# A change to a kernel

A Trainium2 kernel in Tile. Each change is traced through the code before it is run; then its result is given, and at the end why.

## The inputs

From the reference program:

~~~python
D_MODEL = 2048
BATCH = 1
SEQ = 256
DEPTH = 1
GDN_HEADS = 8
GDN_HEAD_DIM = 128
GDN_WIDTH = GDN_HEADS * GDN_HEAD_DIM
GDN_CONV = 4
GDN_CHUNK = 64
MOBA_HEADS = 8
MOBA_HEAD_DIM = 128
MOBA_WIDTH = MOBA_HEADS * MOBA_HEAD_DIM
MOBA_BLOCK = 256
MOBA_TOPK = 3
MOBA_Q_CHUNK = 16
REL_BUCKETS = 32
REL_MAX_DIST = 2048
D_FF = ((8 * D_MODEL // 3 + 255) // 256) * 256
PROJ_SPLITS = (GDN_WIDTH,) * 4 + (GDN_HEADS,) * 2 + (MOBA_WIDTH,) * 3 + (D_MODEL,) * 2
D_PROJ = sum(PROJ_SPLITS)
RMS_EPS = 1e-6
NEG_INF = -1e30
DEPTH_2 = 2
N_A = DEPTH_2 // 2
N_B = DEPTH_2 - N_A
A_QK_DIM = 128
A_V_DIM = 2 * A_QK_DIM
A_HEADS = D_MODEL // A_V_DIM
A_WIDTH = A_HEADS * A_V_DIM
B_HEAD_DIM = 128
B_HEADS = D_MODEL // B_HEAD_DIM
B_WIDTH = B_HEADS * B_HEAD_DIM
BLOCK = 128
NEG = -1e30
EPS = 1e-5
DN_ALPHA = (2.0 * DEPTH_2) ** 0.25
DN_BETA = (8.0 * DEPTH_2) ** -0.25
_drawn_inputs = setup_inputs
def setup_inputs(seed=0):
    out = dict(first_inputs(seed))
    for name, value in second_inputs(seed + 1).items():
        if name != "x":
            out[name + "_2"] = value
    return out
def setup_inputs(seed=0):
    import zlib
    import numpy as np
    out = dict(_drawn_inputs(seed))
    spreads = {}
    factors = {'q_norm_w': 4.722,
     'k_norm_w': 4.987,
     'b_mod_2': 5.634,
     'a_lam_q2_2': 2.698,
     'a_lam_k2_2': 8.0,
     'a_subln_g_2': 8.0,
     'kv_b_mod_2': 8.0}
    for name, (base, spread) in spreads.items():
        noise = np.random.default_rng([zlib.crc32(name.encode()), seed]).standard_normal(out[name].shape)
        drawn = base * np.exp(spread * noise) if base else spread * noise
        out[name] = __import__('jax').numpy.asarray(drawn.astype(out[name].dtype))
    for name, factor in factors.items():
        out[name] = (out[name] * factor).astype(out[name].dtype)
    return out
~~~

## The kernel

This version passes the check below. Parts that the changes do not touch are left out, as marked.

~~~python
from contextlib import ExitStack
import numpy as np
import concourse.bass as bass
import concourse.tile as tile
from concourse import mybir
from concourse._compat import with_exitstack
import concourse._compat as _compat
def _quiet(msg, *args, **kwargs):
    pass
_compat.warn_once_per_call_stack = _quiet
_compat.log.warn_once_per_call_stack = _quiet
bass.log.warn_once_per_call_stack = _quiet
# ... lines 13 to 15 left out
OP = mybir.AluOpType
# ... lines 17 to 19 left out
P = 128
D = 2048
KT = 16
# ... lines 23 to 25 left out
CH = 64
# ... lines 27 to 38 left out
CST = {}
# ... lines 40 to 46 left out
def shape_constants():
# ... lines 48 to 62 left out
    out["flip"] = r + c == 127
# ... lines 64 to 68 left out
    return [np.concatenate([np.asarray(out[n], np.float32) for n, _ in l], axis=1) for l in (CONSTS, MASKS)]
# ... lines 70 to 81 left out
class Task:
    def __init__(self, gen):
        self.gen = gen
        self.done = False
# ... lines 86 to 92 stand in the diff
    def __init__(self, w, n, blocks, lhs, done, needs=None, before=None):
        self.w, self.n, self.blocks, self.lhs, self.done = w, n, blocks, lhs, done
        self.needs = needs or {}
        self.before = before
# ... lines 97 to 100 left out
def fl(x):
    return x.rearrange("p a b -> p (a b)")
def v8(t):
    return t.rearrange("p t h d -> p (t h) d")
class Kernel:
    def __init__(self, ctx, tc, a, dbg=None):
        self.ctx, self.tc, self.nc, self.a = ctx, tc, tc.nc, a
        self.dbg = dbg or {}
# ... lines 109 to 115 stand in the diff
        if name in self.dbg:
            self.nc.gpsimd.dma_start(self.dbg[name], ap)
    def col(self, name, i=0, n=1):
        o = COL[name][0] + i
        return self.cols[:, o:o + n]
    def cst(self, name):
        lo, hi = CST[name]
        return (self.masks if any(n == name for n, _ in MASKS) else self.consts)[:, lo:hi]
    def m8(self, name):
        return self.cst(name)[:, None, :].to_broadcast([P, 8, P])
    def bank(self):
        return self.bgp.tile([P, 512], F32, name="bg", tag="bg")
    def tr(self, out, in_):
        self.nc.tensor.transpose(out, in_, self.cst("ident"))
    def mm(self, out, lhsT, rhs, start=True, stop=True):
        self.nc.tensor.matmul(out, lhsT, rhs, start=start, stop=stop)
    def spawn(self, gen, urgent=False):
        t = Task(gen)
        (self.urgent if urgent else self.tasks).append(t)
        return t
    def bg_step(self, n=1):
        for t in list(self.urgent):
# ... lines 138 to 147 stand in the diff
            self.bg_step(1)
            n += 1
            assert n < 10000, "a task waits for what never comes"
    def drain(self, tasks):
        self.until(lambda: all(t.done for t in tasks))
    def rsqrt(self, out, ss, scale, eps):
        self.nc.scalar.activation(out, ss, AF.Sqrt, bias=eps, scale=scale)
        self.nc.vector.reciprocal(out, out)
    def parts(self, hi, lo, src, scale=None):
        nc = self.nc
        if scale is None:
            nc.scalar.activation(hi, src, AF.Copy)
            nc.vector.tensor_tensor(lo, src, hi.bitcast(F32), op=OP.subtract)
        else:
            nc.scalar.activation(hi, src, AF.Copy, scale=scale)
            nc.vector.scalar_tensor_tensor(lo, src, scale, hi.bitcast(F32), op0=OP.mult, op1=OP.subtract)
# ... lines 164 to 180 left out
    def transposed(self, src, dst, scale=None):
        for i in range(2):
            ps = self.bank()
            for h in range(4):
                self.tr(ps[:, h * P:(h + 1) * P], src[:, i, h])
            o = dst[:, :, i * P:(i + 1) * P]
            if scale is None:
                self.nc.scalar.activation(o, r3(ps), AF.Copy)
            else:
                self.nc.scalar.activation(o, r3(ps), AF.Copy, scale=scale)
    def to_lhs(self, src, i, hi, lo, k0, scale=None, scales=None):
        ps = self.bank()
        for j in range(4):
            self.tr(ps[:, j * P:(j + 1) * P], src[:, j * P:(j + 1) * P])
        sl = slice(i * P, (i + 1) * P)
# ... lines 196 to 201 left out
        ps = self.bank()
# ... lines 203 to 211 left out
        sl = slice(i * P, (i + 1) * P)
        self.parts(hi[:, k0:k0 + 4, sl], lo[:, k0:k0 + 4, sl], r3(tmp))
    AHEAD, LOOK = 2, 2
    def run(self, groups):
# ... lines 216 to 218 left out
        raws, his, ps = {}, {}, {}
# ... lines 220 to 225 left out
        def split(p):
            i, h = pieces[p]
            src = raws[i][:, 2 * h:2 * h + 2, :]
            hi = self.whi.tile([P, 2, 512], F32R, name="whi")
            lo = self.wlo.tile([P, 2, 512], F32R, name="wlo")
            nc.scalar.activation(hi, src, AF.Copy)
            nc.vector.tensor_tensor(lo, src, hi.bitcast(F32), op=OP.subtract)
            his[p] = (hi, lo)
            if h:
                del raws[i]
        for p, (i, h) in enumerate(pieces):
            g, b = blocks[i]
            start = h == 0 and b == g.blocks[0]
            while n_dma < min(len(blocks), i + 1 + self.AHEAD):
# ... lines 240 to 244 left out
            while n_split < min(len(pieces), p + 1 + self.LOOK):
# ... lines 246 to 250 left out
                ps = [self.mmp.tile([P, 512], F32, name=f"mm{t}", tag="mm") for t in range(2)]
            hi, lo = his.pop(p)
            for kk in range(2):
                xh, xl = g.lhs(4 * b + 2 * h + kk)
                first = start and kk == 0
                last = b == g.blocks[-1] and h == 1 and kk == 1
                for t in range(2):
                    sl = slice(t * P, (t + 1) * P)
                    self.mm(ps[t], xh[:, sl], hi[:, kk], first, False)
                    self.mm(ps[t], xh[:, sl], lo[:, kk], False, False)
                    self.mm(ps[t], xl[:, sl], hi[:, kk], False, last)
# ... lines 262 to 292 stand in the diff
            for j in range(4):
                self.mm(ps[:, j:j + 1], acc[:, j * P:(j + 1) * P], self.cst("ones")[:, 0:1])
            self.nc.vector.tensor_scalar(out, ps[:, 0:4], add, None, op0=OP.add)
        return fin
    def mod_row(self, out):
        def fin(acc):
            ps = self.bank()
            self.mm(ps, self.cst("ones"), acc)
# ... lines 301 to 308 stand in the diff
        self.wraw = self.pool("wraw", bufs=3)
        self.whi = self.pool("whi", bufs=4)
        self.wlo = self.pool("wlo", bufs=4)
        self.mmp = self.pool("mmp", bufs=4, space=PSUM)
        self.bgp = self.pool("bgp", bufs=4, space=PSUM)
        self.drp = self.pool("drp", space=DRAM)
# ... lines 315 to 317 left out
        self.eps6 = base.tile([P, 1], F32, name="eps6")
        nc.vector.memset(self.eps6, 1e-6)
        self.eps5 = base.tile([P, 1], F32, name="eps5")
        nc.vector.memset(self.eps5, 1e-5)
        self.st = base.tile([P, 64], F32, name="st")
        self.A0 = [base.tile([P, KT, 256], F32R, name=n) for n in ("A0h", "A0l")]
        self.cact = base.tile([P, KT], F32, name="cact")
# ... lines 325 to 331 left out
        for p in (self.drp, self.bgp, self.mmp, self.wlo, self.whi, self.wraw, self.base):
            p.release()
    def lhs0(self, kt):
        return self.A0[0][:, kt], self.A0[1][:, kt]
    def phase1(self):
        nc, a, st = self.nc, self.a, self.st
        w = a["w_in"]
        pb = self.pool("pb")
# ... lines 340 to 390 stand in the diff
        nc.vector.tensor_scalar(qnc, self.col("qn"), P ** -0.5, None, op0=OP.mult)
# ... lines 392 to 397 stand in the diff
                    need = 9 if which == "v" else 1
                    self.until(lambda: mo["stage"][0] >= need)
                t = p1.tile([P, 2, 4, P], F32, name="mo" + which, tag={"q": "Kd", "k": "QTd", "v": "AT"}[which])
                mo[which, hg] = t
                for i in range(2):
                    nc.scalar.activation(t[:, i].rearrange("p h d -> p (h d)"), ps[i], AF.Copy,
                                         scale=rs[:, i:i + 1])
                if which == "v":
                    mo["task", hg] = self.spawn(moba(hg))
# ... lines 407 to 412 stand in the diff
                nc.scalar.activation(sq, v8(x), AF.Square)
                nc.vector.tensor_reduce(f[:, 8 * i:8 * i + 8], sq, axis=AX.X, op=OP.add)
            yield
            self.rsqrt(f, f, 1.0 / P, self.eps6)
# ... lines 417 to 419 left out
            QT = p1.tile([P, 4, 256], F32, name="moQT", tag="tC")
            KT_ = p1.tile([P, 4, 256], F32, name="moKT", tag="tD")
            self.transposed(q, QT, qnc)
            yield
            self.transposed(k, KT_, self.col("kn"))
            mo["stage"][hg] = 1
            yield
            s = p1.tile([P, 4, 384], F32, name="mos", tag="rv")
            for h in range(4):
                ps = self.bank()
                self.mm(ps[:, 0:P], QT[:, h, 0:P], KT_[:, h, 0:P])
                self.mm(ps[:, P:384], QT[:, h, P:256], KT_[:, h, :])
                nc.vector.tensor_tensor(s[:, h, 0:P], ps[:, 0:P], bias[:, 4 * hg + h, P:256], op=OP.add)
                nc.vector.tensor_tensor(s[:, h, P:384], ps[:, P:384], bias[:, 4 * hg + h, :], op=OP.add)
                if h % 2:
                    yield
            nm = p1.tile([P, 8], F32, name="monm", tag="monm")
# ... lines 437 to 439 left out
            sm = p1.tile([P, 8], F32, name="mosm", tag="mosm")
            for h in range(4):
                for i, sl in enumerate((slice(0, P), slice(P, 384))):
                    n = 4 * i + h
                    nc.scalar.activation(s[:, h, sl], s[:, h, sl], AF.Exp, bias=nm[:, n:n + 1],
                                         accum_out=sm[:, n:n + 1])
# ... lines 446 to 448 left out
            pT = p1.tile([P, 4, 384], F32, name="mopT", tag="rw")
# ... lines 450 to 515 left out
        def conv_done(which, hg):
            def f(ps):
                prev = {"k": ("q", hg), "v": ("k", hg), "q": ("v", hg - 1)}[which]
                if prev in gd:
                    self.until(lambda: gd["conv", prev].done)
                if hg == 1:
                    self.until(lambda: gd["stage"][0] >= 1)
                raw = pa.tile([P, 2, 4, P], F32, name="craw", tag="craw")
                for i in range(2):
                    nc.scalar.activation(raw[:, i].rearrange("p h d -> p (h d)"), ps[i], AF.Copy,
                                         scale=rs[:, i:i + 1])
                gd["conv", (which, hg)] = self.spawn(conv(which, hg, raw))
                gd[which, hg] = None
                if which == "v":
                    gd["task", hg] = self.spawn(gdn(hg))
            return f
        def conv(which, hg, raw):
            up = pa.tile([P, 4, 260], F32, name="up", tag="up")
            nc.vector.memset(up[:, :, 0:4], 0.0)
            self.transposed(raw, up[:, :, 4:260])
            yield
            acc = pa.tile([P, 4, 256], F32, name="c" + which, tag="c" + which)
            w0 = {"q": 0, "k": 8, "v": 16}[which] + 4 * hg
            for h in range(4):
                wc = lambda j: cw[:, w0 + h, j:j + 1]
                nc.vector.tensor_scalar(acc[:, h], up[:, h, 1:257], wc(0), None, op0=OP.mult)
                for j in range(1, 4):
                    nc.vector.scalar_tensor_tensor(acc[:, h], up[:, h, 1 + j:257 + j], wc(j), acc[:, h],
# ... lines 544 to 547 left out
            nc.scalar.activation(th, acc, AF.Tanh)
            nc.vector.scalar_tensor_tensor(acc, th, 1.0, acc, op0=OP.add, op1=OP.mult)
            gd[which, hg] = acc
            if hg == 0:
                self.dump("c" + which, acc)
            yield
        def gdn(hg):
# ... lines 555 to 561 stand in the diff
            QT, KTr, VT = (gd[x, hg] for x in "qkv")
            beta, g, Gc, bg, kd = (sm[x] for x in ("beta", "g", "G", "bg", "kd"))
            t4 = lambda name, tag: p1.tile([P, 2, 4, P], F32, name=name, tag=tag)
            sq = [p1.tile([P, 4, 256], F32, name=f"gsq{i}", tag="t" + "AB"[i]) for i in range(2)]
            nc.scalar.activation(sq[0], QT, AF.Square)
            nc.scalar.activation(sq[1], KTr, AF.Square)
            ps = self.bank()
            for x in range(2):
                for i in range(2):
                    for h in range(4):
                        n = 8 * x + 4 * i + h
                        self.mm(ps[:, n:n + 1], sq[x][:, h, i * P:(i + 1) * P], self.cst("ones")[:, 0:1])
            rqk = p1.tile([P, 4, 4], F32, name="rqk", tag="rqk")
            self.rsqrt(fl(rqk), ps[:, 0:16], 1.0, self.eps6)
            rq = p1.tile([P, 2, 4], F32, name="rq", tag="rq")
# ... lines 577 to 579 left out
            for src, dst, sc in ((KTr, Kn, rqk[:, 2:4]), (VT, rv, beta[:, :, hs])):
                for i in range(2):
                    ps = self.bank()
# ... lines 583 to 586 left out
            KTn = p1.tile([P, 4, 256], F32, name="KTn", tag="tE")
# ... lines 588 to 593 left out
            dl, da, eg = t4("dl", "tA"), t4("da", "tB"), t4("eg", "tC")
            for i in range(2):
                ps = self.bank()
                for h in range(4):
                    self.mm(ps[:, h * P:(h + 1) * P], g[:, i, 4 * hg + h:4 * hg + h + 1].to_broadcast([P, P]),
                            self.cst("mtri"))
# ... lines 600 to 670 left out
            for c in range(4):
                i, r0 = c // 2, CH * (c % 2)
                rr = slice(r0, r0 + CH)
# ... lines 674 to 701 left out
            sq = t4("gosq", "tD")
# ... lines 703 to 798 left out
        def open_sq():
# ... lines 800 to 802 left out
            self.sq = pr["sq"].tile([P, 512], F32, name="sq")
        def wo_done(n):
            def f(ps):
# ... lines 806 to 808 left out
                for i in range(2):
                    nc.vector.tensor_tensor(self.h[:, i, sl], self.h[:, i, sl], ps[i], op=OP.add)
                    nc.scalar.activation(self.sq, self.h[:, i, sl], AF.Square,
                                         accum_out=ssf[:, 4 * i + n:4 * i + n + 1])
                self.ut[n] = self.spawn(ugen(n), urgent=True)
            return f
        def ugen(n):
            yield
            for i in range(2):
                self.to_lhs(self.h[:, i, 512 * n:512 * n + 512], i, self.A0[0], self.A0[1], 4 * n,
                            scales=[self.col("norm_ffn", 4 * n + j) for j in range(4)])
                yield
        for n in range(4):
            G.append(Group(a["w_out"], n, range(4), lambda kt: (pr["mix"][0][:, kt], pr["mix"][1][:, kt]), wo_done(n),
# ... lines 823 to 826 left out
    def small_mm(self, ps, wh, wl):
        for i in range(2):
            o = ps[:, 16 * i:16 * i + 16]
            sl = slice(i * P, (i + 1) * P)
            for kt in range(KT):
                xh, xl = self.lhs0(kt)
                self.mm(o, xh[:, sl], wh[:, kt], kt == 0, False)
                self.mm(o, xh[:, sl], wl[:, kt], False, False)
                self.mm(o, xl[:, sl], wh[:, kt], False, kt == KT - 1)
    def phase_ffn(self):
        nc, a, st, G = self.nc, self.a, self.st, self.groups
        f = {}
        r2, r2h, r2q, ss = (st[:, 16 + 2 * j:18 + 2 * j] for j in range(4))
        m = self.mods
        def open_ffn():
            nc.vector.tensor_reduce(ss, self.ssf.rearrange("p (a b) -> p a b", a=2), axis=AX.X, op=OP.add)
            self.rsqrt(r2, ss, 1.0 / D, self.eps6)
            nc.vector.tensor_scalar(r2h, r2, 0.5, None, op0=OP.mult)
            nc.vector.tensor_tensor(r2q, r2, r2h, op=OP.mult)
# ... lines 846 to 852 stand in the diff
            for l, base in ((0, 0), (2, 2), (1, 4)):
                wt, bt, off = (wk, bk, 0) if l == 2 else (wm, bm, 12 * l)
                for n in range(8 if l == 2 else 12):
                    b = bt[:, 512 * (off + n):512 * (off + n) + 512]
# ... lines 857 to 865 stand in the diff
            def fn(ps):
                t = f["pool"].tile([P, 2, 512], F32, name="fg", tag="fg", bufs=2)
                for i in range(2):
                    nc.scalar.activation(t[:, i], ps[i], AF.Tanh, scale=r2h[:, i:i + 1])
# ... lines 870 to 872 left out
        def u_done(n):
            def fn(ps):
                t = gt[n]
                for i in range(2):
                    nc.vector.scalar_tensor_tensor(t[:, i], ps[i], r2q[:, i:i + 1], t[:, i], op0=OP.mult, op1=OP.mult)
# ... lines 878 to 884 stand in the diff
                self.to_lhs(t[:, i], i, hi, lo, 0)
            yield
        def lhs_h(kt):
            hi, lo = hid[kt // 4]
            return hi[:, kt % 4], lo[:, kt % 4]
        def d_done(n, last):
            def fn(ps):
# ... lines 892 to 894 left out
                if last:
                    if n == 0:
                        self.mod_until(24)
                    self.xt[n] = self.spawn(xgen(n), urgent=True)
                if n == 3 and not last:
                    self.dump("h_half", self.h)
            return fn
        def xgen(n):
            yield
            for i in range(2):
                self.modulated(self.h[:, i, 512 * n:512 * n + 512], i, 4 * n, m[:, 0], m[:, 1], *self.A0)
                yield
        self.xt = {}
        for part in (range(0, 6), range(6, 11)):
            for n in part:
                G.append(Group(a["w_fg"], n, range(4), self.lhs0, g_done(n), before=open_ffn if n == 0 else None,
                               needs={b: (lambda b=b: self.ut[b]) for b in range(4)} if n == 0 else None))
                G.append(Group(a["w_fu"], n, range(4), self.lhs0, u_done(n)))
            for n in range(4):
                G.append(Group(a["w_fd"], n, part, lhs_h, d_done(n, part[0] > 0),
                               needs={b: (lambda b=b: ht[b]) for b in part} if n == 0 else None))
        self.f = f
    def phase_a(self):
        nc, a, st, G = self.nc, self.a, self.st, self.groups
        w = a["a_w_in"]
        o = self.ax = {}
        raw, g, at = {}, {}, {}
        slope = [2.0 ** -(h + 1) for h in range(8)]
        def open_a():
            self.f["pool"].release()
            self.dump("x1", self.h)
            o["yp"] = self.pool("ay")
            o["y"] = [o["yp"].tile([P, KT, 256], F32R, name=n) for n in ("AYh", "AYl")]
            o["pool"] = self.pool("at")
            pr = o["pool"].tile([P, 2], F32, name="lampr")
            lam = self.col("lam", 0, 4)
            nc.vector.tensor_tensor(pr, lam[:, 0:4:2], lam[:, 1:4:2], op=OP.mult)
            ps = self.bank()
            self.mm(ps[:, 0:2], self.cst("ones"), pr)
            nc.scalar.activation(pr, ps[:, 0:2], AF.Exp)
            nl = o["nlam"] = o["pool"].tile([P, 1], F32, name="nlam")
            nc.vector.scalar_tensor_tensor(nl, pr[:, 0:1], 0.8 - 0.6, pr[:, 1:2], op0=OP.add, op1=OP.subtract)
            nc.vector.tensor_scalar(nl, nl, -1.0, None, op0=OP.mult)
            sc = o["sub"] = o["pool"].tile([P, 2], F32, name="sub")
# ... lines 939 to 969 stand in the diff
            oo = p.tile([P, 2, 512], F32, name="ao", tag="ao")
            dist = self.cst("dist")
            sm, nm = (p.tile([P, 4], F32, name="a" + n, tag="a" + n) for n in ("sm", "nm"))
            segs = (slice(0, P), slice(P, 384))
            for hh in range(2):
                s = p.tile([P, 2, 384], F32, name="as", tag="as")
                sl = -slope[2 * j + hh]
                for c in range(2):
                    hc = 2 * hh + c
                    ps = self.bank()
                    self.mm(ps[:, 0:P], QT[:, hc, 0:P], KT_[:, hc, 0:P])
                    self.mm(ps[:, P:384], QT[:, hc, P:256], KT_[:, hc, :])
# ... lines 982 to 988 left out
                for c in range(2):
                    for i in range(2):
                        n = 2 * i + c
                        nc.scalar.activation(s[:, c, segs[i]], s[:, c, segs[i]], AF.Exp, bias=nm[:, n:n + 1],
                                             accum_out=sm[:, n:n + 1])
# ... lines 994 to 1003 left out
                ps = self.bank()
                for n in range(3):
                    self.tr(ps[:, n * P:(n + 1) * P], s[:, 0, n * P:(n + 1) * P])
                nc.scalar.activation(pT, ps[:, 0:384], AF.Copy)
                yield
                ps = self.bank()
                vv = lambda i: v[:, i, 2 * hh:2 * hh + 2].rearrange("p h d -> p (h d)")
                self.mm(ps[:, 0:256], pT[:, 0:P], vv(0))
                self.mm(ps[:, 256:512], pT[:, P:256], vv(0), True, False)
                self.mm(ps[:, 256:512], pT[:, 256:384], vv(1), False, True)
# ... lines 1014 to 1020 stand in the diff
            self.rsqrt(f, f, 1.0 / 256, self.eps5)
            o4 = oo.rearrange("p t (h d) -> p (t h) d", h=2)
            nc.vector.tensor_tensor(o4, o4, bc(f, 256), op=OP.mult)
# ... lines 1024 to 1030 stand in the diff
                self.to_lhs(oo[:, i], i, o["y"][0], o["y"][1], 4 * j, scales=[o["sub"][:, n % 2:n % 2 + 1] for n in range(4)])
            yield
# ... lines 1033 to 1040 stand in the diff
            first = False
        def y_done(n):
            def f(ps):
                if n == 0:
                    self.mod_until(20)
                    self.drain([at[j] for j in range(4)])
                    o["pool"].release()
                    o["bn"] = self.modp.tile([P, 2, 4, 6], F32, name="bn")
                sl = slice(512 * n, 512 * n + 512)
                for i in range(2):
                    t = self.modp.tile([P, 512], F32, name="mtmp", tag="mtmp", bufs=2)
                    nc.vector.tensor_tensor(t, ps[i], self.grow[0][:, sl], op=OP.mult)
# ... lines 1053 to 1056 left out
        for n in range(4):
            G.append(Group(a["a_w_out"], n, range(4), lambda kt: (o["y"][0][:, kt], o["y"][1][:, kt]), y_done(n),
                           needs={b: (lambda b=b: at[b]) for b in range(4)} if n == 0 else None))
    def norm_rows(self, i, out):
        nc, st = self.nc, self.st
        mv, rstd = st[:, 32 + 4 * i:34 + 4 * i], st[:, 34 + 4 * i:35 + 4 * i]
        nc.vector.bn_aggr(mv, self.ax["bn"][:, i])
        self.rsqrt(rstd, mv[:, 1:2], 1.0, self.eps5)
        nc.vector.tensor_scalar(out, self.h[:, i], mv[:, 0:1], rstd, op0=OP.subtract, op1=OP.mult)
    def phase_b(self):
        nc, a, st, G = self.nc, self.a, self.st, self.groups
        o = self.bx = {}
# ... lines 1069 to 1076 stand in the diff
            o["Y"] = [o["p2"].tile([P, 8, 256], F32R, name=n) for n in ("BYh", "BYl")]
            o["pool"] = self.pool("bt")
            lg, lb = self.col("lng0", 0, 16), self.col("lnb0", 0, 16)
            for x, (sh, sc) in enumerate(((2, 3), (4, 5))):
# ... lines 1081 to 1085 left out
            for n in range(4):
                lt[n] = self.spawn(kvgen(n), urgent=True)
        def kvgen(n):
            for i in range(2):
                ps = self.bank()
                for j in range(4):
                    kt = 4 * n + j
                    self.tr(ps[:, j * P:(j + 1) * P], self.h[:, i, kt * P:(kt + 1) * P])
                self.mod_parts(ps, i, 4 * n, m[:, 6], m[:, 7], *self.A0)
            yield
        def hgen():
# ... lines 1097 to 1100 left out
            for n in range(4):
                sl = slice(512 * n, 512 * n + 512)
                gr, br = (o["pool"].tile([P, 512], F32, name="row" + x, tag="row" + x) for x in "gb")
                for t, src in ((gr, a["ln_g"]), (br, a["ln_b"])):
                    nc.gpsimd.dma_start(t, bass.AP(tensor=src.tensor, offset=src.offset + 512 * n, ap=[[0, P], [1, 512]]))
# ... lines 1106 to 1110 left out
            self.dump("x2", self.h)
            o["x2"] = self.drp.tile([P, 2, D], F32, name="x2")
# ... lines 1113 to 1116 left out
        def fgen():
# ... lines 1118 to 1134 left out
            nc.vector.tensor_tensor(fl(lf), mn, l1p, op=OP.subtract)
            yield
            ps = self.bank()
            self.mm(ps[:, 0:16], self.cst("tri"), lf[:, 0])
            self.mm(ps[:, 16:32], self.cst("ones"), lf[:, 0], True, False)
            self.mm(ps[:, 16:32], self.cst("tri"), lf[:, 1], False, True)
            F = o["F"] = p.tile([P, 2, 16], F32, name="F")
            nc.vector.tensor_copy(fl(F), ps[:, 0:32])
            self.dump("F", F)
            yield
        def k_first():
            lt["h"] = self.spawn(hgen())
            lt["f"] = self.spawn(fgen())
        def raw_done(which, j):
            def f(ps):
                if j:
                    need = 9 if which == "v" else 1
                    self.until(lambda: o.get(("stage", j - 1), 0) >= need)
                if which == "q":
                    self.until(lambda: lt["k", j].done)
                t = raw[which, j] = o["pool"].tile([P, 2, 4, P], F32, name="br" + which,
                                                   tag="brv" if which == "v" else "brk")
                for i in range(2):
                    nc.scalar.activation(t[:, i].rearrange("p h d -> p (h d)"), ps[i], AF.Copy)
                if which == "k":
                    lt["k", j] = self.spawn(kgen(j))
                if which == "q":
                    at[j] = self.spawn(attn(j))
            return f
        def g_done(j):
            def f(ps):
                if j:
                    self.until(lambda: at[j - 1].done)
                t = g[j] = o["pool2"].tile([P, 2, 512], F32, name="bg_", tag="bg_")
                for i in range(2):
                    nc.scalar.activation(t[:, i], ps[i], AF.Tanh, scale=0.5)
                    nc.vector.scalar_tensor_tensor(t[:, i], t[:, i], 1.0, ps[i], op0=OP.add, op1=OP.mult)
# ... lines 1172 to 1185 stand in the diff
            self.transposed(q, QT, P ** -0.5)
            o["stage", j] = 1
            yield
            oo = p.tile([P, 2, 4, P], F32, name="bo", tag="bo", bufs=2)
            negc = self.cst("negc")
# ... lines 1191 to 1193 left out
            for hh in range(2):
                s = p.tile([P, 2, 384], F32, name="bs", tag="bs")
                for c in range(2):
                    h = 2 * hh + c
                    hg = 4 * j + h
                    ps = self.bank()
                    l0, l1 = (lf[:, i, hg:hg + 1].to_broadcast([P, P]) for i in range(2))
                    self.mm(ps[:, 0:P], l0, self.cst("tri"))
                    self.mm(ps[:, P:256], l0, self.cst("ones"), True, False)
                    self.mm(ps[:, P:256], l1, self.cst("tri"), False, True)
# ... lines 1204 to 1206 left out
                for c in range(2):
                    h = 2 * hh + c
                    hg = 4 * j + h
                    ps = self.bank()
                    self.mm(ps[:, 0:P], QT[:, h, 0:P], KT_[:, h, 0:P])
                    self.mm(ps[:, P:384], QT[:, h, P:256], KT_[:, h, :])
# ... lines 1213 to 1219 left out
                for c in range(2):
                    for i in range(2):
                        n = 2 * i + c
                        nc.scalar.activation(s[:, c, segs[i]], s[:, c, segs[i]], AF.Exp, bias=nm[:, n:n + 1],
                                             accum_out=sm[:, n:n + 1])
# ... lines 1225 to 1227 left out
                for c in range(2):
                    ps = self.bank()
                    for n in range(3):
                        self.tr(ps[:, n * P:(n + 1) * P], s[:, c, n * P:(n + 1) * P])
                    nc.scalar.activation(pT[:, c], ps[:, 0:384], AF.Copy)
                yield
                ps = self.bank()
# ... lines 1235 to 1243 left out
                if hh:
                    o["stage", j] = 9
                yield
# ... lines 1247 to 1253 stand in the diff
            hi, lo = o["Y"] if j < 2 else self.A0
            for i in range(2):
                self.to_lhs(of[:, i], i, hi, lo, 4 * (j % 2), scale=0.5)
            yield
        wk, wb = a["kv_w"], a["b_w_in"]
        lhs1 = lambda kt: (o["H"][0][:, kt], o["H"][1][:, kt])
        first = True
        for c, j in [(c, j) for j in range(2) for c in "kvqg"] + [(c, j) for j in (2, 3) for c in "kvq"] + \
# ... lines 1262 to 1269 left out
            G.append(Group(wk if c in "kv" else wb, {"k": 0, "v": 4, "q": 0, "g": 4}[c] + j, range(4),
                           self.lhs0 if c in "kv" else lhs1, g_done(j) if c == "g" else raw_done(c, j),
                           before=before, needs=needs))
        def lhs_y(kt):
            hi, lo = o["Y"] if kt < 8 else self.A0
            return hi[:, kt % 8], lo[:, kt % 8]
# ... lines 1276 to 1282 stand in the diff
                    self.h = self.ph.tile([P, 2, D], F32, name="h2")
                    nc.sync.dma_start(self.h, o["x2"])
                    o["pool"].release()
                    o["fin"] = self.pool("fin")
                    o["rows"] = [o["fin"].tile([P, D], F32, name="fr" + x) for x in "gb"]
                    for t, src in zip(o["rows"], (a["ln_g"], a["ln_b"])):
                        nc.gpsimd.dma_start(t, bass.AP(tensor=src.tensor, offset=src.offset + D, ap=[[0, P], [1, D]]))
                    self.spawn(late(ps), urgent=True)
# ... lines 1291 to 1293 left out
        def late(ps):
            for _ in range(4):
                yield
            evac(ps, 0)
            yield
        def evac(ps, n):
# ... lines 1300 to 1306 stand in the diff
            G.append(Group(a["b_w_out"], n, range(4), lhs_y, y_done(n),
                           needs={b: (lambda b=b: at[b]) for b in range(4)} if n == 0 else None))
    def finish(self):
        nc, o, out, st = self.nc, self.bx, self.a["out"], self.st
        gr, br = o["rows"]
        for i in range(2):
            mv, rstd = st[:, 32 + 4 * i:34 + 4 * i], st[:, 34 + 4 * i:35 + 4 * i]
            nc.vector.bn_aggr(mv, self.ax["bn"][:, i])
            self.rsqrt(rstd, mv[:, 1:2], 1.0, self.eps5)
# ... lines 1316 to 1321 left out
        o["fin"].release()
        o["p2"].release()
        self.modp.release()
        self.ph.release()
# ... lines 1326 to 1334 left out
def lay_out(i):
    h = {}
    x = i["x"][0]
    h["x"] = x.reshape(2, P, D)
    h["xT"] = x.T.reshape(KT, P, 256).transpose(1, 0, 2)
# ... lines 1340 to 1344 left out
    parts = [p[:, s:s + 512] for grp in ((qb, kb, vb), (qa, ka, va)) for s in (0, 512) for p in grp]
# ... lines 1346 to 1384 left out
~~~

## The check

Each version is built for the chip and then run in the instruction-level simulator with its race detector on. The run must end, and the outputs must be finite and agree with the reference within bounds. A version can fail by a data race, a semaphore race, a deadlock, NaN or inf, wrong values, a read of memory that it has not written, or a refusal by the build. The simulator fills memory that was never written with NaN and refuses most reads of bytes that still belong to an earlier tile. Tile gives a tile its slot at its first write; tiles of one tag take their slots in the order in which the code first writes them, while other ready work may be reordered; a deadlock over slots is found when the kernel is built. The race detector takes semaphore waits and drains, with what follows from them, as order. Queue order serves between TensorE's matmuls and transposes, except in the row-tile case below; on another engine it does not order a compute instruction's write after an earlier compute instruction's read, whatever the distance. It also counts as data races, when nothing orders them, two engines on one PSUM bank and 32-partition quadrant, reads included; two matmuls from different row tiles of one tiling mode into one bank and quadrant; and two Pool instructions in which different Q7 cores both read or both write the same 16 partitions, the cores being counted from each operand's start partition. A wait on an engine's compute instruction covers its earlier compute instructions. Most reads of SBUF or PSUM bytes last written under another tensor's name are refused, padding included.

## Change 1, to the kernel above

~~~diff
--- before.py
+++ after.py
@@ -86,7 +86,7 @@
     def step(self):
         if not self.done:
             try:
-                next(self.gen)
+                return next(self.gen)
             except StopIteration:
                 self.done = True
 class Group:
@@ -109,7 +109,7 @@
         self.tasks, self.urgent, self.rr = [], [], 0
         self.bg_rate = 1
         self.groups = []
-        self.modq, self.mod_cur, self.mod_acc, self.mod_rate, self.mod_floor = [], None, 0.0, 0.0, 4
+        self.modq, self.modl, self.mod_k, self.mod_fin, self.mod_acc, self.mod_rate, self.mod_floor = [], [], 0, 0, 0.0, 0.0, 0
     def pool(self, name, bufs=1, **kw):
         return self.tc.alloc_tile_pool(name=name, bufs=bufs, **kw)
     def dump(self, name, ap):
@@ -138,10 +138,13 @@
             t.step()
         self.urgent = [t for t in self.urgent if not t.done]
         for _ in range(n):
-            self.tasks = [t for t in self.tasks if not t.done]
-            if self.tasks:
-                self.rr = (self.rr + 1) % len(self.tasks)
-                self.tasks[self.rr].step()
+            for t in list(self.tasks):
+                waits = t.step()
+                self.tasks.remove(t)
+                if not t.done:
+                    self.tasks.append(t)
+                if not waits:
+                    break
     def until(self, cond):
         n = 0
         while not cond():
@@ -262,31 +265,38 @@
             if h == 1 and b == g.blocks[-1]:
                 g.done(ps)
             self.bg_step(self.bg_rate)
+    MOD_LAG = 2
     def mod_tick(self):
         self.mod_acc += self.mod_rate
         while self.mod_acc >= 1.0:
             self.mod_acc -= 1.0
             if len(self.modq) > self.mod_floor:
-                self.mod_piece()
-    def mod_piece(self):
-        nc = self.nc
+                self.mod_load()
+            if len(self.modl) > self.MOD_LAG:
+                self.mod_use()
+    def mod_load(self):
         w, n, brow, fin = self.modq[0]
-        if self.mod_cur is None:
-            acc = self.modp.tile([P, 512], F32, name="macc", tag="macc", bufs=2)
-            nc.vector.memset(acc, 0.0)
-            nc.sync.dma_start(acc[0:1, :], brow)
-            self.mod_cur = [acc, 0]
-        acc, k = self.mod_cur
-        t = self.modp.tile([P, 2, 512], F32, name="mraw", tag="mraw", bufs=2)
-        nc.sync.dma_start(t, w[n, k // 4][:, (k % 4) * 512:(k % 4 + 2) * 512].rearrange("p (k n) -> p k n", k=2))
+        if self.mod_k == 0:
+            self.mod_acc_t = self.modr.tile([P, 512], F32, name="macc", tag="macc", bufs=2)
+            self.nc.gpsimd.memset(self.mod_acc_t, 0.0)
+            self.nc.sync.dma_start(self.mod_acc_t[0:1, :], brow)
+        k = self.mod_k
+        t = self.modr.tile([P, 2, 512], F32, name="mraw", tag="mraw", bufs=self.MOD_LAG + 1)
+        self.nc.sync.dma_start(t, w[n, k // 4][:, (k % 4) * 512:(k % 4 + 2) * 512].rearrange("p (k n) -> p k n", k=2))
+        self.mod_k = k + 2
+        last = self.mod_k == KT
+        self.modl.append((self.mod_acc_t, t, k, fin if last else None))
+        if last:
+            self.modq.pop(0)
+            self.mod_k = 0
+    def mod_use(self):
+        acc, t, k, fin = self.modl.pop(0)
         for j in range(2):
-            nc.vector.scalar_tensor_tensor(acc, t[:, j], self.cact[:, k + j:k + j + 1], acc,
-                                           op0=OP.mult, op1=OP.add)
-        self.mod_cur[1] = k = k + 2
-        if k == KT:
-            self.modq.pop(0)
-            self.mod_cur = None
+            self.nc.vector.scalar_tensor_tensor(acc, t[:, j], self.cact[:, k + j:k + j + 1], acc,
+                                                op0=OP.mult, op1=OP.add)
+        if fin:
             fin(acc)
+            self.mod_fin += 1
     def mod_col(self, out, add):
         def fin(acc):
             ps = self.bank()
@@ -301,8 +311,11 @@
             self.nc.scalar.activation(out, ps, AF.Copy)
         return fin
     def mod_until(self, left):
-        while len(self.modq) > left:
-            self.mod_piece()
+        while self.mod_fin < 32 - left:
+            if len(self.modq) > left and len(self.modl) <= self.MOD_LAG:
+                self.mod_load()
+            else:
+                self.mod_use()
     def build(self):
         nc, a = self.nc, self.a
         base = self.base = self.pool("base")
@@ -340,51 +353,62 @@
         Bh, Bl = (pb.tile([P, 8, 256], F32R, name=n) for n in ("Bh", "Bl"))
         pa = self.pool("pa")
         rs, rsh = st[:, 2:4], st[:, 4:6]
-        px = self.pool("px")
-        for q in range(8):
-            xt = px.tile([P, 2, 256], F32, name="xt", tag="xt", bufs=4)
-            nc.scalar.dma_start(xt, a["xT"][:, 2 * q:2 * q + 2, :])
-            for j in range(2):
-                kt = 2 * q + j
-                self.parts(self.A0[0][:, kt], self.A0[1][:, kt], xt[:, j], self.col("norm_mix", kt))
-        scr = px.tile([P, D], F32, name="scr")
-        for t in range(2):
-            xr = px.tile([P, D], F32, name="xr", tag="xr")
-            nc.gpsimd.dma_start(xr, a["x"][t])
-            nc.scalar.activation(scr, xr, AF.Square, accum_out=st[:, t:t + 1])
-        self.rsqrt(rs, st[:, 0:2], 1.0 / D, self.eps6)
-        nc.vector.tensor_scalar(rsh, rs, 0.5, None, op0=OP.mult)
-        ch = px.tile([P, KT], F32, name="ch")
-        nc.vector.tensor_scalar(ch, self.col("c", 0, 16), 0.5, None, op0=OP.mult)
-        nc.scalar.activation(self.cact, ch, AF.Tanh)
-        nc.vector.scalar_tensor_tensor(self.cact, self.cact, 1.0, ch, op0=OP.add, op1=OP.mult)
-        px.release()
         p1 = self.pool("p1")
+        xts = [p1.tile([P, 4, 256], F32, name=f"xt{q}", tag="t" + "ABCD"[q]) for q in range(4)]
+        for q in range(4):
+            nc.scalar.dma_start(xts[q], a["xT"][:, 4 * q:4 * q + 4, :])
         nc.gpsimd.dma_start(self.consts, a["consts"])
         self.masks = p1.tile([P, NMSK], F32, name="masks")
         nc.gpsimd.dma_start(self.masks, a["masks"])
+        def begin():
+            for q in range(4):
+                for j in range(4):
+                    kt = 4 * q + j
+                    self.parts(self.A0[0][:, kt], self.A0[1][:, kt], xts[q][:, j], self.col("norm_mix", kt))
+                    if j % 2:
+                        yield
+            xr = [p1.tile([P, D], F32, name="xr0", tag="skew"), pa.tile([P, D], F32, name="xr1", tag="on")]
+            for t in range(2):
+                nc.gpsimd.dma_start(xr[t], a["x"][t])
+            ch = p1.tile([P, KT], F32, name="ch")
+            nc.vector.tensor_scalar(ch, self.col("c", 0, 16), 0.5, None, op0=OP.mult)
+            nc.scalar.activation(self.cact, ch, AF.Tanh)
+            nc.vector.scalar_tensor_tensor(self.cact, self.cact, 1.0, ch, op0=OP.add, op1=OP.mult)
+            yield
+            yield
+            yield
+            for t in range(2):
+                nc.scalar.activation(xr[t], xr[t], AF.Square, accum_out=st[:, t:t + 1])
+                yield
+            self.rsqrt(rs, st[:, 0:2], 1.0 / D, self.eps6)
+            nc.vector.tensor_scalar(rsh, rs, 0.5, None, op0=OP.mult)
+            yield
+            hot = p1.tile([33, 512], F32, name="hot", tag="tA")
+            nc.gpsimd.dma_start(hot, a["hot"])
+            yield
+            ps = self.bank()
+            self.mm(ps[0:8, :], relb, hot)
+            vals = p1.tile([8, 512], F32, name="vals", tag="tB")
+            nc.vector.tensor_copy(vals, ps[0:8, :])
+            dv = self.drp.tile([8, 512], F32, name="dvals")
+            nc.gpsimd.dma_start(dv, vals)
+            bias = mo["bias"] = pa.tile([P, 8, 256], F32, name="bias", tag="on")
+            skew = p1.tile([P, 8, 256], F32, name="skew", tag="skew")
+            dva = dv[:, :]
+            nc.gpsimd.dma_start(skew, bass.AP(tensor=dva.tensor, offset=dva.offset, ap=[[1, P], [512, 8], [1, 256]]))
+            for _ in range(4):
+                yield
+            for n in range(4):
+                ps = self.bank()
+                self.mm(ps, self.cst("flip"), fl(skew[:, 2 * n:2 * n + 2]))
+                nc.scalar.activation(fl(bias[:, 2 * n:2 * n + 2]), ps, AF.Copy)
+                yield
+            self.dump("bias", bias)
         rowc = p1.tile([P, 16], F32, name="rowc")
         nc.gpsimd.dma_start(rowc, bass.AP(tensor=a["rows"].tensor, offset=a["rows"].offset, ap=[[0, P], [1, 16]]))
         relb = p1.tile([33, 8], F32, name="relb")
         nc.vector.memset(relb, 1.0)
         nc.gpsimd.dma_start(relb[0:32, :], a["rel_bias"])
-        hot = p1.tile([33, 512], F32, name="hot", tag="tA")
-        nc.gpsimd.dma_start(hot, a["hot"])
-        ps = self.bank()
-        self.mm(ps[0:8, :], relb, hot)
-        vals = p1.tile([8, 512], F32, name="vals", tag="tB")
-        nc.vector.tensor_copy(vals, ps[0:8, :])
-        dv = self.drp.tile([8, 512], F32, name="dvals")
-        nc.gpsimd.dma_start(dv, vals)
-        bias = pa.tile([P, 8, 256], F32, name="bias", tag="on")
-        skew = p1.tile([P, 8, 256], F32, name="skew", tag="skew")
-        dva = dv[:, :]
-        nc.gpsimd.dma_start(skew, bass.AP(tensor=dva.tensor, offset=dva.offset, ap=[[1, P], [512, 8], [1, 256]]))
-        for n in range(4):
-            ps = self.bank()
-            self.mm(ps, self.cst("flip"), fl(skew[:, 2 * n:2 * n + 2]))
-            nc.scalar.activation(fl(bias[:, 2 * n:2 * n + 2]), ps, AF.Copy)
-        self.dump("bias", bias)
         cw = p1.tile([P, 24, 4], F32, name="cw")
         nc.vector.tensor_scalar(fl(cw), self.col("conv", 0, 96), 0.5, None, op0=OP.mult)
         qnc = p1.tile([P, 1], F32, name="qnc")
@@ -392,6 +416,9 @@
         G = self.groups
         ncol = iter(range(99))
         mo = {"stage": {0: 0, 1: 0}}
+        xs = mo["begin"] = self.spawn(begin(), urgent=True)
+        for _ in range(2):
+            xs.step()
         def mo_done(which, hg):
             def f(ps):
                 if hg == 1:
@@ -407,6 +434,9 @@
             return f
         def moba(hg):
             q, k, v = (mo[x, hg] for x in "qkv")
+            while not mo["begin"].done:
+                yield True
+            bias = mo["bias"]
             f = p1.tile([P, 16], F32, name="mof", tag="mof")
             for i, x in enumerate((q, k)):
                 sq = p1.tile([P, 8, P], F32, name="mosq", tag="tC")
@@ -555,7 +585,7 @@
             hs = slice(4 * hg, 4 * hg + 4)
             while not (gd["conv", ("v", hg)].done and gd["small"].done and mo["task", 1].done
                        and (hg == 0 or gd["task", 0].done)):
-                yield
+                yield True
             if hg == 0:
                 gd["on"] = pa.tile([P, 2, 8, P], F32, name="on", tag="on")
             on = gd["on"][:, :, hs]
@@ -846,7 +876,8 @@
             self.pr["m"].release()
             self.pr["sq"].release()
             self.modp = self.pool("modp")
-            self.grow = [self.modp.tile([P, D], F32, name="grow", tag="grow")]
+            self.modr = self.pool("modr", side="right")
+            self.grow = [self.modp.tile([P, D], F32, name=f"grow{l}") for l in range(2)]
             wm, wk, bm, bk = a["w_mod"], a["w_kvmod"], a["b_mod"], a["b_kvmod"]
             def item(wt, n, b, fin):
                 self.modq.append((wt, n, b, fin))
@@ -857,9 +888,9 @@
                     if n < 8:
                         fin = self.mod_col(m[:, base + n // 4, 4 * (n % 4):4 * (n % 4) + 4], float(n // 4))
                     else:
-                        fin = self.mod_row(self.grow[0][:, 512 * (n - 8):512 * (n - 8) + 512])
+                        fin = self.mod_row(self.grow[l][:, 512 * (n - 8):512 * (n - 8) + 512])
                     item(wt, off + n, b, fin)
-            self.mod_rate = 1.3
+            self.mod_rate = 1.25
             f["pool"] = self.pool("ffn")
         gt, hid, ht = {}, {}, {}
         def g_done(n):
@@ -878,7 +909,7 @@
                 ht[n] = self.spawn(hgen(n, t), urgent=True)
             return fn
         def hgen(n, t):
-            hi, lo = (f["pool"].tile([P, 4, 256], F32R, name=x, tag=x, bufs=7) for x in ("hidh", "hidl"))
+            hi, lo = (f["pool"].tile([P, 4, 256], F32R, name=x, tag=x, bufs=6) for x in ("hidh", "hidl"))
             hid[n] = (hi, lo)
             yield
             for i in range(2):
@@ -939,31 +970,41 @@
             nc.vector.tensor_scalar(sc, self.col("subln", 0, 2), 0.5 * (1.0 - (0.8 - 0.6)), None, op0=OP.mult)
         def raw_done(which, j):
             def f(ps):
-                if j:
-                    need = 9 if which == "v" else 1
-                    self.until(lambda: o.get(("stage", j - 1), 0) >= need)
-                t = raw[which, j] = o["pool"].tile([P, 2, 4, P], F32, name="ar" + which, tag="ar" + which)
+                if which == "v" and j:
+                    self.until(lambda: o.get(("stage", j - 1), 0) >= 9)
+                if which == "k":
+                    self.until(lambda: tq[j].done)
+                if which == "q" and j:
+                    self.until(lambda: o.get(("stage", j - 1), 0) >= 1)
+                t = raw[which, j] = o["pool"].tile([P, 2, 4, P], F32, name="ar" + which,
+                                                   tag="arv" if which == "v" else "arq")
                 for i in range(2):
                     nc.scalar.activation(t[:, i].rearrange("p h d -> p (h d)"), ps[i], AF.Copy)
+                if which == "q":
+                    tq[j] = self.spawn(qgen(j))
                 if which == "v":
                     at[j] = self.spawn(attn(j))
             return f
         def g_done(j):
             def f(ps):
-                if j > 1:
-                    self.until(lambda: at[j - 2].done)
-                t = g[j] = o["pool"].tile([P, 2, 512], F32, name="ag", tag="ag", bufs=2)
+                if j:
+                    self.until(lambda: at[j - 1].done)
+                t = g[j] = o["pool"].tile([P, 2, 512], F32, name="ag", tag="ag")
                 for i in range(2):
                     nc.scalar.activation(t[:, i], ps[i], AF.Tanh, scale=0.5)
                     nc.vector.scalar_tensor_tensor(t[:, i], t[:, i], 1.0, ps[i], op0=OP.add, op1=OP.mult)
             return f
+        tq = {}
+        def qgen(j):
+            while j and o.get(("stage", j - 1), 0) < 9:
+                yield True
+            QT = raw["QT", j] = o["pool"].tile([P, 4, 256], F32, name="aQT", tag="aQT")
+            self.transposed(raw["q", j], QT, P ** -0.5)
+            yield
         def attn(j):
             p = o["pool"]
-            q, k, v = (raw[x, j] for x in "qkv")
-            QT = p.tile([P, 4, 256], F32, name="aQT", tag="aQT")
+            k, v, QT = raw["k", j], raw["v", j], raw["QT", j]
             KT_ = p.tile([P, 4, 256], F32, name="aKT", tag="aKT")
-            self.transposed(q, QT, P ** -0.5)
-            yield
             self.transposed(k, KT_)
             o["stage", j] = 1
             yield
@@ -1014,7 +1055,7 @@
                 nc.scalar.activation(oo[:, :, 256 * hh:256 * hh + 256], r3(ps, 2), AF.Copy)
                 yield
             o["stage", j] = 9
-            sq = p.tile([P, 2, 512], F32, name="asq", tag="aQT")
+            sq = p.tile([P, 2, 512], F32, name="asq", tag="aKT")
             f = p.tile([P, 4], F32, name="af", tag="af")
             nc.scalar.activation(sq, oo, AF.Square)
             nc.vector.tensor_reduce(f, sq.rearrange("p t (h d) -> p (t h) d", h=2), axis=AX.X, op=OP.add)
@@ -1024,7 +1065,7 @@
             if j == 0:
                 self.dump("ao0", oo)
             while j not in g:
-                yield
+                yield True
             nc.vector.tensor_tensor(oo, oo, g[j], op=OP.mult)
             yield
             for i in range(2):
@@ -1033,8 +1074,7 @@
         def seq(c, j):
             return {"q": j, "k": 4 + j, "v": 8 + j, "g": 12 + j}[c]
         first = True
-        for c, j in [(c, j) for j in range(2) for c in "qkvg"] + [(c, j) for j in (2, 3) for c in "qkv"] + \
-                [("g", 2), ("g", 3)]:
+        for c, j in [(c, j) for j in range(4) for c in "qkvg"]:
             G.append(Group(w, seq(c, j), range(4), self.lhs0, g_done(j) if c == "g" else raw_done(c, j),
                            before=open_a if first else None,
                            needs={b: (lambda b=b: self.xt[b]) for b in range(4)} if first else None))
@@ -1069,8 +1109,8 @@
         m = self.mods
         raw, g, at, lt = {}, {}, {}, {}
         def open_b():
-            self.mod_until(4)
-            self.mod_floor = 0
+            self.mod_until(0)
+            self.modr.release()
             self.ax["yp"].release()
             o["p2"] = self.pool("b2")
             o["H"] = [o["p2"].tile([P, KT, 256], F32R, name=n) for n in ("BHh", "BHl")]
@@ -1172,14 +1212,14 @@
             return f
         def kgen(j):
             while j and o.get(("stage", j - 1), 0) < 8:
-                yield
+                yield True
             KT_ = raw["KT", j] = o["pool"].tile([P, 4, 256], F32, name="bKT", tag="bKT")
             self.transposed(raw["k", j], KT_)
             yield
         def attn(j):
             q, v = raw["q", j], raw["v", j]
             while not (lt["k", j].done and lt["f"].done and lt["h"].done):
-                yield
+                yield True
             p = o["pool2"]
             KT_ = raw["KT", j]
             QT = p.tile([P, 4, 256], F32, name="bQT", tag="bQT")
@@ -1247,7 +1287,7 @@
             if j == 0:
                 self.dump("bo0", oo)
             while j not in g:
-                yield
+                yield True
             of = oo.rearrange("p t h d -> p t (h d)")
             nc.vector.tensor_tensor(of, of, g[j], op=OP.mult)
             yield
@@ -1276,7 +1316,6 @@
         def y_done(n):
             def f(ps):
                 if n == 0:
-                    self.mod_until(0)
                     self.drain([at[j] for j in range(4)])
                     o["pool2"].release()
                     self.ph = self.pool("ph2", side="right")
@@ -1300,7 +1339,7 @@
             sl = slice(512 * n, 512 * n + 512)
             for i in range(2):
                 t = self.modp.tile([P, 512], F32, name="mtmp", tag="mtmp", bufs=2)
-                nc.vector.tensor_tensor(t, ps[i], self.grow[0][:, sl], op=OP.mult)
+                nc.vector.tensor_tensor(t, ps[i], self.grow[1][:, sl], op=OP.mult)
                 nc.vector.scalar_tensor_tensor(self.h[:, i, sl], self.h[:, i, sl], ALPHA, t, op0=OP.mult, op1=OP.add)
                 nc.vector.bn_stats(self.ax["bn"][:, i, n], self.h[:, i, sl])
         for n in range(4):
~~~

### Trace

1. The hunks in order.
- `Task.step` returns the yielded value.
- `__init__` replaces `mod_cur` by `modl`, `mod_k` and `mod_fin`; the floor becomes 0.
- `bg_step` skips tasks that yield True.
- The mod stream splits into `mod_load` and `mod_use`, with `mraw` bufs=3 and `macc` bufs=2 in the pool `modr`.
- `mod_until` counts `mod_fin`.
- Phase 1 drops the pool `px`. The x loads go to tags tA to tD, and the A0 split, the row sums of squares, `rs`, `rsh`, `cact` and `bias` move into the urgent generator `begin`.
- Two explicit `xs.step()` calls are added. `moba` waits for `begin`; `gdn` yields True.
- `modr` sits on the right side, `grow` becomes two tiles, the rate 1.25, and hid bufs go from 7 to 6.
- In phase A, q and k share `arq`, `qgen` is new, `ag` has one slot, `asq` moves to tag aKT, and the group order is qkvg for every j.
- `open_b` calls `mod_until(0)` and releases `modr`. Phase B yields True in its waits and reads `grow[1]`.

2. Scheduler. `waits = t.step()` moves each task to the back and stops at the first that yields something falsy. A task that finishes returns None, so it also breaks the loop. If all tasks yield True, the copy `list(self.tasks)` ends the pass. No endless loop exists here.

3. Mod stream, slots. Could a fourth `mraw` be live? `mod_tick` loads and then uses when `len(self.modl) > 2`. Entries go 0,1,2,3→2, then 3→2 each time. In `mod_until`, loading needs `len(self.modl) <= self.MOD_LAG`, so the maximum is again 3, against bufs=3. An item has 8 loads (k = 0, 2, ..., 14). The next item's `macc` opens while the previous one has at most two unused pieces, so two accumulators are live against bufs=2. Closed.

4. Mod stream, counts. Items number 12 + 8 + 12 = 32. `mod_until(24)` ends with `mod_fin` at 8 or more, which includes the eight column items of layer 0. `mod_until(20)` ends at 12 or more, which includes the four rows of `grow[0]`. `mod_until(0)` ends at 32, where `modl` is empty, before `self.modr.release()`. When `len(modq)` equals `left` and more fins are wanted, the wanted entries are in `modl`, so `pop(0)` has something. `grow[1]` is separate from `grow[0]`, so removing the floor of 4 overwrites no row still needed. Closed.

5. Is the Pool `memset` of `macc` followed safely by the DMA and Vector accesses? The tile is in SBUF and all three accesses go through the tile's own history, so the waits are generated. Pool touches no PSUM here.

6. Phase 1, A0. `Group` pieces use kt = 4b + 2h + kk, so piece p reads kt 2p and 2p+1. `begin` yields after each pair of kt. The two explicit steps write kt 0 to 3. Before piece p there have been 2 + p steps, which cover kt up to 2p + 3. Piece 0 finds kt 0 and 1 and piece 7 finds 14 and 15. The A0 reads are covered.

7. Phase 1, the values read at the end of a group. `rs` is `st[:, 2:4]`; its writer is now `self.rsqrt(rs, st[:, 0:2], 1.0 / D, self.eps6)` inside `begin`. The reader is `nc.scalar.activation(t[:, i]..., ps[i], AF.Copy, scale=rs[:, i:i + 1])` in `mo_done`. Which comes first in the code's issue order? Count the steps of `begin`:
- Steps 1 to 8 do the kt pairs, each ending at `if j % 2: yield`.
- Step 9 issues the `xr` loads, `ch` and `cact`, and ends at the first of three bare yields.
- Steps 10 and 11 end at the second and third.
- Step 12 does the Square for t=0, step 13 the Square for t=1.
- Step 14 writes `rs` and `rsh`.

8. Count the steps made before the first `g.done`. Two come from `for _ in range(2): xs.step()`. An urgent task is stepped once per `bg_step` call, whatever `bg_rate` is, since the urgent loop stands outside `for _ in range(n)`. The run loop calls `if h == 1 and b == g.blocks[-1]: g.done(ps)` first and `self.bg_step(self.bg_rate)` after it. A projection over 16 kt has 8 pieces, so 7 `bg_step` calls precede the first done: 2 + 7 = 9 steps. Step 14 is five steps away.

9. Can anything in `mo_done` supply the missing steps? Its only wait is `if hg == 1: ... self.until(lambda: mo["stage"][0] >= need)`. The first projected part by `lay_out` is qb at column 0, so hg = 0 and no `until` runs. `while not mo["begin"].done: yield True` stands in `moba`, which is spawned only after q, k and v were evacuated. A different first group would not help by itself: `conv_done` also scales by `rs`. The Group constructions of phase 1 and part of the run loop are left out; they predate `begin` and the diff adds no wait on it.

10. What does the read meet? The removed block wrote `rs` at construction, before any group. Now k at hg 0 is done after 2 + 15 = 17 steps and does find `rs`, but q at hg 0 is read at 9. Tile derives dependencies from accesses in traced order, so a read traced before its write gets no wait on that write; the later write instead waits for the read. No printed line writes `st[:, 2:4]` earlier. `st` comes from `base`, and its lines show only `self.st = base.tile([P, 64], F32, name="st")`. The Scalar copy therefore takes its per-partition scale from bytes never written, on every schedule.

11. Remaining phase 1 tags. `hot` (tA) and `vals` (tB) follow the parts that read `xts`. `skew` reuses the slot of `xr0` after its Square, and `bias` in tag "on" follows `xr1`'s Square. moba's tC and tD uses wait for `begin`. For hg 1 the waits on stage 0 imply that `begin` is done, which also precedes the conv groups. Closed.

12. Phase A slots. q of j then k of j share `arq`, and k waits on `tq[j].done`, whose last act is the transposition of q. The next q waits on stage ≥ 1, set after `self.transposed(k, KT_)`. `asq` in aKT is allocated and read in the same step that sets stage 9, so `attn(j+1)` cannot open `KT_` between. `ag` waits on `at[j-1].done`, and g of j-1 is already set in the qkvg order. No cycle appears.

13. hid with 6 slots: part 0 holds tiles 0 to 5, and tile 6 is written after all four down groups of part 0. Space: FFN changes by +8 (`grow`) +4 (`mraw`) −8 (hid) = +4 KiB, and phase A by +12 −8 = +4 KiB. The constants' widths are left out, so neither total can be formed.

14. Weighing. The space growth is only possible trouble. The read of `rs` five steps before its write is fixed by the loop counts. It should surface first as a read of never-written memory; if the read were allowed through, the NaN fill would carry it into q of MoBA. The forecast is the uninitialised read.

Verdict before the run: it reads memory that it has not written, or goes out of bounds (chance of passing: 6 in 100).

### Result

The version read memory that it had not written, or went out of bounds.

~~~text
RuntimeError: Attempt to read data for sbuf tensor st_84 (id: 10) accessed memory that's uninitialized
~~~

## Trying a fix

Steps 7 to 10 of the trace found it: "st_84" is the [P, 64] tile "st", whose columns 2:4 are `rs`, read by `mo_done` after 9 steps of `begin` but written in step 14. The repair can make the evacuation wait until that write is issued. A flag set there keeps the bias work overlapped.

~~~diff
--- before.py
+++ after.py
@@ -383,4 +383,5 @@
             self.rsqrt(rs, st[:, 0:2], 1.0 / D, self.eps6)
             nc.vector.tensor_scalar(rsh, rs, 0.5, None, op0=OP.mult)
+            mo["rs"] = True
             yield
             hot = p1.tile([33, 512], F32, name="hot", tag="tA")
@@ -422,4 +423,5 @@
         def mo_done(which, hg):
             def f(ps):
+                self.until(lambda: "rs" in mo)
                 if hg == 1:
                     need = 9 if which == "v" else 1
~~~

At the first evacuation `until` makes five more `bg_step` calls, so step 14 issues `rs` and `rsh` before the copy. `begin` waits for no group, so the wait ends. `conv_done` likely follows in group order and is covered. The new risk is small, since the PSUM tiles are only held across those steps. A fault hidden behind this one, in the left-out small projection, the mod stream or the new slots of phase A, remains possible. Chance of passing: 77 in 100.

The patched version passed the check.

The run confirms that making the q evacuation at hg 0 wait for the `rs` write removes the fault. The patch cures it; the patched version was not run on a chip. The five steps up to `rs` are now issued before the first evacuation, not between later pieces, and the bias work is still issued later. The forecast's "`conv_done` likely follows in group order" is a guess at left-out lines. Its evacuation also scales by `rs`, so the same wait could stand there.

## Why change 1 failed

The rule that decides the case is Tile's, not the chip's: it derives dependencies from the accesses in the order in which the code issues them, so a read issued before a write never waits for it. Before the change the straight-line `rsqrt`, issued ahead of every group, protected the read.

A chip would be harmed too (not run): ScalarE applies scale per partition before the function, so q would be multiplied by whatever those bytes held.

The trace in hindsight. Steps 7 to 10 decided it, and the recount gives the same numbers, including 17 for k at hg 0. Step 9 rested on left-out lines, the Group constructions and part of the run loop; the patched version, which adds only the flag and the wait in `mo_done`, passed and so agrees with it. Step 13 could form no total for space; that the failing version reached the simulator, and that the patched version passed, settles that it fits. The patched version keeps the mod stream, the phase A tags and the right-side pool as the change made them, so the closures of steps 3, 4 and 12 stand as far as the check goes.

To carry over. When straight-line setup moves into a generator stepped between matmul pieces, count the steps issued before each consumer of every value it writes, including small statistics read at evacuation, and, wherever the write's step number is the larger, issue the write earlier or hold the consumer back until it is issued.
